# A change to a kernel

A Trainium2 kernel in Tile for eight cores. Each change is traced through the code before it is run; then its result is given, and at the end why.

## The reference

~~~python
import math
import jax, jax.numpy as jnp
from jax import lax
import numpy as np
D_MODEL = 1024
BATCH = 1
SEQ = 2048
DEPTH = 1
SSD_HEAD_DIM = 64
SSD_HEADS = D_MODEL // SSD_HEAD_DIM
D_SSD = SSD_HEADS * SSD_HEAD_DIM
SSD_GROUPS = 2
SSD_HEADS_PER_GROUP = SSD_HEADS // SSD_GROUPS
D_STATE = 128
SSD_CONV = 4
SSD_CHUNK = 128
CONV_DIM = D_SSD + 2 * SSD_GROUPS * D_STATE
GM_HEAD_DIM = 128
GM_HEADS = D_MODEL // GM_HEAD_DIM
D_GM = GM_HEADS * GM_HEAD_DIM
GM_CHUNK = 128
D_MIX = D_SSD + D_GM
N_IN = D_SSD + CONV_DIM + SSD_HEADS + 2 * D_GM
D_FF = ((8 * D_MODEL // 3 + 255) // 256) * 256
FF_CONV = 3
N_MOD = 6
EPS = 1e-6
kernel_name = "hybrid_ssd_gmlp_convffn_adaln"
def rmsnorm(x, g):
    xf = x.astype(jnp.float32)
    y = xf * lax.rsqrt(jnp.mean(xf * xf, axis=-1, keepdims=True) + EPS)
    return (y * g.astype(jnp.float32)).astype(x.dtype)
def causal_dwconv(x, w, b):
    k, ch = w.shape
    y = lax.conv_general_dilated(x, w[:, None, :].astype(x.dtype), window_strides=(1,), padding=[(k - 1, 0)], dimension_numbers=("NWC", "WIO", "NWC"), feature_group_count=ch)
    return y + b.astype(x.dtype)
def ssd_chunked(xh, dt, a, bm, cm):
    bsz, s = xh.shape[:2]
    nc = s // SSD_CHUNK
    chunk = lambda t: t.reshape((bsz, nc, SSD_CHUNK) + t.shape[2:])
    xc = chunk(xh * dt[..., None])
    bc, cc = chunk(bm), chunk(cm)
    a_cs = jnp.cumsum(jnp.moveaxis(chunk(dt * a), 2, -1), axis=-1)
    causal = jnp.tril(jnp.ones((SSD_CHUNK, SSD_CHUNK), dtype=bool))
    seg = jnp.where(causal, a_cs[..., :, None] - a_cs[..., None, :], -jnp.inf)
    cb = jnp.einsum("bclgn,bcsgn->bcgls", cc, bc)
    att = cb[:, :, :, None] * jnp.exp(seg)
    y_diag = jnp.einsum("bcgrls,bcsgrp->bclgrp", att, xc)
    decay_st = jnp.moveaxis(jnp.exp(a_cs[..., -1:] - a_cs), -1, 2)
    states = jnp.einsum("bclgn,bclgrp->bcgrpn", bc, xc * decay_st[..., None])
    chunk_decay = jnp.exp(a_cs[..., -1])
    def step(h, inp):
        st, dec = inp
        return h * dec[..., None, None] + st, h
    h0 = jnp.zeros_like(states[:, 0])
    _, prev = lax.scan(step, h0, (jnp.moveaxis(states, 1, 0), jnp.moveaxis(chunk_decay, 1, 0)))
    prev = jnp.moveaxis(prev, 0, 1)
    decay_out = jnp.moveaxis(jnp.exp(a_cs), -1, 2)
    y_off = jnp.einsum("bclgn,bcgrpn->bclgrp", cc, prev) * decay_out[..., None]
    return (y_diag + y_off).reshape(xh.shape)
def hybrid_mixer(h, w_in, conv_w, conv_b, dt_bias, a_log, d_skip, ssd_norm_g, v_norm_g, ws, bs, gm_out_g, w_out):
    bsz, s, _ = h.shape
    f32 = jnp.float32
    proj = h @ w_in
    z, xbc, dt_raw, gm = jnp.split(proj, [D_SSD, D_SSD + CONV_DIM, D_SSD + CONV_DIM + SSD_HEADS], axis=-1)
    xbc = jax.nn.silu(causal_dwconv(xbc, conv_w, conv_b))
    xs, bm, cm = jnp.split(xbc, [D_SSD, D_SSD + SSD_GROUPS * D_STATE], axis=-1)
    xs = xs.astype(f32).reshape(bsz, s, SSD_GROUPS, SSD_HEADS_PER_GROUP, SSD_HEAD_DIM)
    bm = bm.astype(f32).reshape(bsz, s, SSD_GROUPS, D_STATE)
    cm = cm.astype(f32).reshape(bsz, s, SSD_GROUPS, D_STATE)
    dt = jax.nn.softplus(dt_raw.astype(f32) + dt_bias.astype(f32)).reshape(bsz, s, SSD_GROUPS, SSD_HEADS_PER_GROUP)
    a = -jnp.exp(a_log.astype(f32)).reshape(SSD_GROUPS, SSD_HEADS_PER_GROUP)
    y = ssd_chunked(xs, dt, a, bm, cm) + d_skip.astype(f32).reshape(SSD_GROUPS, SSD_HEADS_PER_GROUP)[..., None] * xs
    gw = SSD_HEADS_PER_GROUP * SSD_HEAD_DIM
    y = y.reshape(bsz, s, SSD_GROUPS, gw) * jax.nn.silu(z.astype(f32)).reshape(bsz, s, SSD_GROUPS, gw)
    y = rmsnorm(y, ssd_norm_g.reshape(SSD_GROUPS, gw)).reshape(bsz, s, D_SSD).astype(h.dtype)
    u, v = jnp.split(jax.nn.gelu(gm, approximate=False), 2, axis=-1)
    v = rmsnorm(v, v_norm_g).reshape(bsz, s // GM_CHUNK, GM_CHUNK, GM_HEADS, GM_HEAD_DIM)
    ws_c = jnp.where(jnp.tril(jnp.ones((GM_CHUNK, GM_CHUNK), dtype=bool)), ws, jnp.zeros_like(ws))
    sv = jnp.einsum("hts,bcshd->bcthd", ws_c, v) + bs.T[:, :, None]
    g_out = rmsnorm(u * sv.reshape(bsz, s, D_GM), gm_out_g)
    return jnp.concatenate([y, g_out], axis=-1) @ w_out
def conv_gated_ffn(h, w_up, conv_w, conv_b, w_down):
    gate, val = jnp.split(h @ w_up, 2, axis=-1)
    gate = causal_dwconv(gate, conv_w, conv_b)
    return (jax.nn.silu(gate) * val) @ w_down
def setup_float32(seed: int = 0) -> dict:
    key = jax.random.key(0)
    ks = jax.random.split(key, 24)
    f32 = jnp.float32
    L = DEPTH
    nrm = lambda k, shape, sc: jax.random.normal(k, shape, f32) * sc
    gain = lambda k, shape: 1.0 + 0.1 * jax.random.normal(k, shape, f32)
    dt0 = jnp.exp(jax.random.uniform(ks[9], (L, SSD_HEADS), f32, math.log(1e-3), math.log(1e-1)))
    return {
        "x": nrm(ks[0], (BATCH, SEQ, D_MODEL), 1.0),
        "c": nrm(ks[1], (BATCH, D_MODEL), 1.0),
        "ada_w": nrm(ks[2], (L, D_MODEL, N_MOD * D_MODEL), 0.5 * D_MODEL ** -0.5),
        "ada_b": nrm(ks[3], (L, N_MOD * D_MODEL), 0.01),
        "norm1_g": gain(ks[4], (L, D_MODEL)),
        "norm2_g": gain(ks[5], (L, D_MODEL)),
        "w_in": nrm(ks[6], (L, D_MODEL, N_IN), D_MODEL ** -0.5),
        "ssd_conv_w": nrm(ks[7], (L, SSD_CONV, CONV_DIM), SSD_CONV ** -0.5),
        "ssd_conv_b": nrm(ks[8], (L, CONV_DIM), 0.01),
        "ssd_dt_bias": dt0 + jnp.log(-jnp.expm1(-dt0)),
        "ssd_a_log": jnp.log(jax.random.uniform(ks[10], (L, SSD_HEADS), f32, 1.0, 16.0)),
        "ssd_d": gain(ks[11], (L, SSD_HEADS)),
        "ssd_norm_g": gain(ks[12], (L, D_SSD)),
        "gm_vnorm_g": gain(ks[13], (L, D_GM)),
        "gm_ws": nrm(ks[14], (L, GM_HEADS, GM_CHUNK, GM_CHUNK), GM_CHUNK ** -0.5),
        "gm_bs": gain(ks[15], (L, GM_HEADS, GM_CHUNK)),
        "gm_out_g": gain(ks[16], (L, D_GM)),
        "w_out": nrm(ks[17], (L, D_MIX, D_MODEL), D_MIX ** -0.5),
        "ff_up": nrm(ks[18], (L, D_MODEL, 2 * D_FF), D_MODEL ** -0.5),
        "ff_conv_w": nrm(ks[19], (L, FF_CONV, D_FF), FF_CONV ** -0.5),
        "ff_conv_b": nrm(ks[20], (L, D_FF), 0.01),
        "ff_down": nrm(ks[21], (L, D_FF, D_MODEL), D_FF ** -0.5),
        "final_g": gain(ks[22], (D_MODEL,)),
    }
def reference_float32(x, c, ada_w, ada_b, norm1_g, norm2_g, w_in, ssd_conv_w, ssd_conv_b, ssd_dt_bias, ssd_a_log, ssd_d, ssd_norm_g, gm_vnorm_g, gm_ws, gm_bs, gm_out_g, w_out, ff_up, ff_conv_w, ff_conv_b, ff_down, final_g):
    c_act = jax.nn.silu(c)
    for l in range(DEPTH):
        mod = (c_act @ ada_w[l] + ada_b[l])[:, None, :]
        sh1, sc1, g1, sh2, sc2, g2 = jnp.split(mod, N_MOD, axis=-1)
        h = rmsnorm(x, norm1_g[l]) * (1 + sc1) + sh1
        x = x + g1 * hybrid_mixer(h, w_in[l], ssd_conv_w[l], ssd_conv_b[l], ssd_dt_bias[l], ssd_a_log[l], ssd_d[l], ssd_norm_g[l], gm_vnorm_g[l], gm_ws[l], gm_bs[l], gm_out_g[l], w_out[l])
        h = rmsnorm(x, norm2_g[l]) * (1 + sc2) + sh2
        x = x + g2 * conv_gated_ffn(h, ff_up[l], ff_conv_w[l], ff_conv_b[l], ff_down[l])
    return rmsnorm(x, final_g)
_drawn_inputs = setup_float32
def setup_float32(seed=0):
    import zlib
    import numpy as np
    out = dict(_drawn_inputs(seed))
    spreads = {}
    factors = {'ada_b': 4.204,
     'ssd_conv_b': 8.0,
     'ssd_d': 3.812,
     'ssd_norm_g': 2.809,
     'gm_vnorm_g': 4.716,
     'gm_bs': 3.466,
     'gm_out_g': 2.724,
     'ff_conv_b': 37.749}
    for name, (base, spread) in spreads.items():
        noise = np.random.default_rng([zlib.crc32(name.encode()), seed]).standard_normal(out[name].shape)
        drawn = base * np.exp(spread * noise) if base else spread * noise
        out[name] = __import__('jax').numpy.asarray(drawn.astype(out[name].dtype))
    for name, factor in factors.items():
        out[name] = (out[name] * factor).astype(out[name].dtype)
    return out
def setup_inputs():
    return {k: jnp.asarray(v).astype(jnp.bfloat16) for k, v in setup_float32(0).items()}
def reference(**inputs):
    out = reference_float32(**{k: v.astype(jnp.float32) for k, v in inputs.items()})
    return jax.tree.map(lambda v: v.astype(jnp.bfloat16), out)
~~~

## The kernel

This version passes the check below. Parts that the changes do not touch are left out, as marked.

~~~python
import numpy as np
import ml_dtypes
import concourse.bass as bass
from concourse.libnrt import ArmIdentity
from concourse.replica_groups import get_dma_mask_from_physical
from concourse import mybir
F32 = mybir.dt.float32
BF = mybir.dt.bfloat16
ACTF = mybir.ActivationFunctionType
ALU = mybir.AluOpType
RG = [list(range(8))]
NARM = 128
EPS = 1e-6
def input_shard_spec():
    eight = ("core_a", "core_b", "hbm")
    return {"c": (None, eight), "ada_w": (None, eight, None)}
def _consts():
    bf = ml_dtypes.bfloat16
    ident = np.eye(128, dtype=np.float32)
    s = np.arange(128)
    negmask = np.where(s[None, :] < s[:, None], -30000.0, 0.0)
    triu = (s[None, :] >= s[:, None]).astype(np.float32)
# ... lines 23 to 46 left out
def kernel(tc, ins, outs):
    nc = tc.nc
    PE, ACT, DVE, POOL, SP = nc.tensor, nc.scalar, nc.vector, nc.gpsimd, nc.sync
# ... lines 50 to 57 left out
    ins = {k: v[tuple(slice(None) for _ in v.shape)] for k, v in ins.items()}
    x_d = ins["x"][0]
    win_d = ins["w_in"][0].rearrange("(ko k) n -> k ko n", k=128)
# ... lines 61 to 64 left out
    PA = {}
# ... lines 66 to 69 left out
    with ExitStack() as st:
        cst = st.enter_context(tc.tile_pool(name="cst", bufs=1))
        ring = st.enter_context(tc.tile_pool(name="ring", bufs=8))
        ps = st.enter_context(tc.tile_pool(name="ps", bufs=6, space=bass.MemoryType.PSUM))
        pt = st.enter_context(tc.tile_pool(name="pt", bufs=2, space=bass.MemoryType.PSUM))
        wk = st.enter_context(tc.tile_pool(name="wk", bufs=3))
        SHARE = {"gT": "g16", "allH": "g16", "hrecv": "g16",
                 "xn": "a4", "yn": "a4", "vg": "b4", "yT": "b4", "vh": "c4", "xn2": "c4",
                 "ada0": "d4", "ada1": "i8", "xw": "d4", "prev": "d4", "uT": "e4", "x2_1": "e4", "go": "f4", "x2_0": "f4",
                 "att": "i8", "x1": "i8", "hT": "hT", "h2T": "hT", "xc": "j4", "gn": "j4",
                 "sz": "sz", "yz": "yz", "dz": "dz", "og0": "a4", "og1": "b4", "og2": "d4", "og3": "j4", "og4": "sz", "og5": "yz", "og6": "dz", "og7": "c4", "xh": "k2", "hsend": "k2", "xhn": "l2", "hsel": "l2", "wsr": "m2", "oc1": "m2", "wsT": "n2", "oc0": "n2",
                 "pay": "q2", "fgb": "q2", "dabs": "o1", "r1": "o1", "dmax": "p1", "dA": "p1"}
        def T(shape, dt, name):
            return cst.tile(shape, dt, name=name, tag=SHARE.get(name, name))
        def PS():
            return ps.tile([128, 512], F32, tag="mm", name="mm")
        def PT():
            return pt.tile([128, 1024], BF, tag="tr", name="tr")
        def PTF():
            return pt.tile([128, 512], F32, tag="tr", name="trf")
        SYNC = mybir.DependencyInfo(mybir.DependencyClass.Sync, mybir.DependencyReason.DATA)
        def after(inst, earlier):
            tc.add_manual_dep(inst.ins, earlier.ins.name, SYNC, reason="dma order")
        cT = T([128, 1], BF, "cT")
        SP.dma_start(out=cT[:], in_=ins["c"].rearrange("o k -> k o"))
        ada0 = T([128, 2048], BF, "ada0")
        ada_src = ins["ada_w"][0]
        SP.dma_start(out=ada0[:], in_=ada_src[:, 0:2048])
        xt = T([128, 2, 1024], BF, "xt")
        SP.dma_start(out=xt[:], in_=x_d[bass.ds(pid * 256, 256), :].rearrange("(c p) d -> p c d", p=128))
        cb = T([128, 512], BF, "cb")
        POOL.dma_start(out=cb[:], in_=d_cb[:, :])
        idb, negm, triu, onesb = cb[:, 0:128], cb[:, 128:256], cb[:, 256:384], cb[:, 384:512]
        xh = T([4, 1024], BF, "xh")
        SP.dma_start(out=xh[:], in_=x_d[bass.ds((pid * 256 + 2044) % 2048, 4), :])
        pcs = T([128, 16], F32, "pcs")
        SP.dma_start(out=pcs[:], in_=d_pc[bass.ds(pid, 1), :].rearrange("o f -> (o f)").partition_broadcast(128))
        prow = T([100, 128], BF, "prow")
        adab = T([48, 128], BF, "adab")
        POOL.dma_start(out=adab[:], in_=ins["ada_b"].flatten().rearrange("(a b) -> a b", b=128))
        off = 0
        pofs = {}
        for nm, n in (("norm1_g", 8), ("norm2_g", 8), ("ssd_conv_w", 48), ("ssd_conv_b", 12), ("ssd_norm_g", 8), ("gm_vnorm_g", 8), ("gm_out_g", 8)):
            src = ins[nm]
            fl = src.flatten().rearrange("(a b) -> a b", b=128)
            POOL.dma_start(out=prow[off:off + n, :], in_=fl)
            pofs[nm] = off
            off += n
        hp = T([16, 3], BF, "hp")
        for i, nm in enumerate(("ssd_dt_bias", "ssd_a_log", "ssd_d")):
            POOL.dma_start(out=hp[:, i:i + 1], in_=ins[nm].rearrange("o h -> h o"))
        f16 = T([16, 96 + 128 + 8 + 128], F32, "f16")
        POOL.dma_start(out=f16[:], in_=d_f16[:, :])
        e3, s2, j8, ones16 = f16[:, 0:96], f16[:, 96:224], f16[:, 224:232], f16[:, 232:360]
        hist = []
        def paced(out, in_, depth=2):
            d = SP.dma_start(out=out, in_=in_)
            if len(hist) >= depth:
                after(d, hist[-depth])
            hist.append(d)
            return d
        def slab(src, c0, n, ko=8):
            t = ring.tile([128, 4096], BF, tag="w", name="w")
            v = t[:, 0:ko * n].rearrange("p (ko n) -> p ko n", ko=ko)
            paced(v, src[:, :, c0:c0 + n])
            return v
        def slabk(src, k0, nk):
            t = ring.tile([128, 4096], BF, tag="w", name="w")
            v = t[:, 0:nk * 1024].rearrange("p (ko n) -> p ko n", ko=nk)
            paced(v, src[:, k0:k0 + nk, :])
            return v
        mhalf = T([128, 2], F32, "mhalf")
        DVE.memset(mhalf[:], -0.5)
        cact = T([128, 1], BF, "cact")
        ACT.activation(cact[:], cT[:], ACTF.Silu)
        modT = T([128, 48], F32, "modT")
        abT = T([128, 48], F32, "abT")
        q = PT()
        PE.transpose(q[:, 0:48], adab[:], idb[0:48, 0:48])
        DVE.tensor_copy(out=abT[:], in_=q[:, 0:48])
        def mods_send(j0, j1, nm, ada):
            n = j1 - j0
            p = PS()
            for j in range(j0, j1):
                PE.matmul(p[:, j - j0:j - j0 + 1], ada[:, (j - j0) * 128:(j - j0 + 1) * 128], cact[:], start=True, stop=True)
            a = T([128, n], F32, "moda" + nm)
            DVE.tensor_copy(out=a[:], in_=p[:, 0:n])
            rcv = T([128, 8, n], F32, "modr" + nm)
            with tc.collective(replica_groups=RG, shared_outs=[rcv[:]], sems=1) as cc:
                inc = cc.remote_dma_broadcast_einops(rcv[:], a[:], remote_sem=cc.sems[0], repeat="R p f -> S p R f")
                cc.wait_inc(cc.sems[0], inc, acquire=[rcv[:]])
                trig = cc.last_trigger
            return rcv, trig
        def mods_sum(j0, j1, rcv):
            n = j1 - j0
            DVE.tensor_reduce(out=modT[:, j0:j1], in_=rcv[:].rearrange("p r j -> p j r"), axis=mybir.AxisListType.X, op=ALU.add)
            DVE.tensor_tensor(out=modT[:, j0:j1], in0=modT[:, j0:j1], in1=abT[:, j0:j1], op=ALU.add)
        wx = [slab(win_d, 1024, 512)]
        dtin = T([128, 8, 16], BF, "dtin")
        SP.dma_start(out=dtin[:], in_=win_d[:, :, 2560:2576])
        rcv0, trig0 = mods_send(0, 16, "0", ada0)
        mods_sum(0, 16, rcv0)
        hist.append(trig0)
        for c0 in (2048, 1536):
            wx.append(slab(win_d, c0, 512))
        for d in hist[-2:]:
            after(d, trig0)
        idf = T([128, 128], F32, "idf")
        SP.dma_start(out=idf[:], in_=d_id[:, :])
        selt = T([96, 24 * 128], BF, "selt")
        paced(selt[:], d_sel[:, :])
        wz = [slab(win_d, 0, 512), slab(win_d, 512, 512)]
        wsr = T([128, 8, 128], BF, "wsr")
        paced(wsr[:], ins["gm_ws"][0].rearrange("h t s -> t h s"))
        bsb = T([128, 8, 128], BF, "bsb")
        paced(bsb[:].rearrange("p h t -> p (h t)"), ins["gm_bs"].flatten().partition_broadcast(128))
        wv = [slab(win_d, 3600, 512), slab(win_d, 4112, 512)]
        ada1 = T([128, 4096], BF, "ada1")
# ... lines 188 to 190 left out
        SP.dma_start(out=prow2[0:66, :], in_=ins["ff_conv_w"].flatten().rearrange("(a b) -> a b", b=128))
        SP.dma_start(out=prow2[66:88, :], in_=ins["ff_conv_b"].flatten().rearrange("(a b) -> a b", b=128))
# ... lines 193 to 195 left out
        DVE.tensor_copy(out=pp[:], in_=q[:, 0:100])
        def P_(nm, j):
            return pp[:, pofs[nm] + j:pofs[nm] + j + 1]
        def rstd_tok(ss, n, name):
            r = T([ss.shape[0], n], F32, name)
            t = T([ss.shape[0], n], F32, name + "t")
            DVE.tensor_scalar(out=t[:], in0=ss, scalar1=1.0 / 1024.0, scalar2=EPS, op0=ALU.mult, op1=ALU.add)
            POOL.tensor_tensor(out=r[:], in0=t[:], in1=mhalf[0:ss.shape[0], 0:n], op=ALU.pow)
            return r
        ssx = T([128, 2], F32, "ssx")
        ssh = T([4, 1], F32, "ssh")
        junk = T([128, 1024], BF, "junk")
        for c in range(2):
            ACT.activation(junk[:], xt[:, c, :], ACTF.Square, accum_out=ssx[:, c:c + 1])
        ACT.activation(junk[0:4, :], xh[:], ACTF.Square, accum_out=ssh[:])
        rx = rstd_tok(ssx[:], 2, "rx")
        rh = rstd_tok(ssh[:], 1, "rh")
# ... lines 213 to 216 left out
        DVE.tensor_scalar(out=xhn[:], in0=xh[:], scalar1=rh[:], scalar2=None, op0=ALU.mult)
        A1 = T([128, 8], F32, "A1")
        DVE.scalar_tensor_tensor(out=A1[:], in0=modT[:, 8:16], scalar=1.0, in1=pp[:, 0:8], op0=ALU.add, op1=ALU.mult)
        hT = T([128, 8, 260], BF, "hT")
# ... lines 221 to 229 left out
        def halo(dst, src, nrow, A, sh):
            q = PT()
            for k in range(8):
                PE.transpose(q[:, k * nrow:(k + 1) * nrow], src[:, k * 128:(k + 1) * 128], idb[0:nrow, 0:nrow])
            t = T([128, 8, nrow], F32, "halo%d" % nrow)
            DVE.tensor_tensor(out=t[:], in0=q[:, 0:8 * nrow].rearrange("p (k n) -> p k n", k=8), in1=A.unsqueeze(2).to_broadcast([128, 8, nrow]), op=ALU.mult)
            DVE.tensor_tensor(out=t[:], in0=t[:], in1=sh.unsqueeze(2).to_broadcast([128, 8, nrow]), op=ALU.add)
            DVE.tensor_scalar(out=dst, in0=t[:], scalar1=pcs[:, 8:9], scalar2=None, op0=ALU.mult)
# ... lines 238 to 243 left out
        DVE.tensor_copy(out=hpf[:], in_=hp[:])
# ... lines 245 to 247 left out
        DVE.tensor_copy(out=h96[:], in_=q[0:96, 0:3])
        rD = T([16, 8], F32, "rD")
        DVE.tensor_scalar(out=rD[:], in0=j8, scalar1=hpf[:, 2:3], scalar2=None, op0=ALU.mult)
        q = PTF()
        PE.matmul(q[:, 0:8], s2, rD[:], start=True, stop=True)
        Dc = T([128, 8], F32, "Dc")
        DVE.tensor_copy(out=Dc[:], in_=q[:, 0:8])
# ... lines 255 to 257 left out
        dabs = T([96, 256], F32, "dabs")
        ACT.activation(dabs[:], p[0:96, 0:256], ACTF.Abs, bias=h96[:, 0:1])
        dmax = T([96, 256], F32, "dmax")
        DVE.tensor_scalar(out=dmax[:], in0=p[0:96, 0:256], scalar1=h96[:, 0:1], scalar2=0.0, op0=ALU.add, op1=ALU.max)
        ACT.activation(dabs[:], dabs[:], ACTF.Exp, scale=-1.0)
        ACT.activation(dabs[:], dabs[:], ACTF.Ln, bias=1.0)
        eA = T([96, 1], F32, "eA")
        ACT.activation(eA[:], h96[:, 1:2], ACTF.Exp)
        dt96 = T([96, 256], F32, "dt96")
        DVE.tensor_tensor(out=dt96[:], in0=dabs[:], in1=dmax[:], op=ALU.add)
        dA = T([96, 256], F32, "dA")
        DVE.tensor_scalar(out=dA[:], in0=dt96[:], scalar1=eA[:], scalar2=-1.0, op0=ALU.mult, op1=ALU.mult)
# ... lines 270 to 274 left out
        asp = T([96, 256], BF, "asp")
        hb = T([96, 256], BF, "hb")
        r1 = T([96, 256], F32, "r1")
        DVE.tensor_copy(out=hb[:], in_=acs[:])
        DVE.tensor_tensor(out=r1[:], in0=acs[:], in1=hb[:], op=ALU.subtract)
        DVE.tensor_copy(out=asp[0:32, :], in_=hb[0:32, :])
        hb2 = T([96, 256], BF, "hb2")
        DVE.tensor_copy(out=hb2[:], in_=r1[:])
        DVE.tensor_copy(out=asp[32:64, :], in_=hb2[32:64, :])
        DVE.tensor_tensor(out=r1[:], in0=r1[:], in1=hb2[:], op=ALU.subtract)
        DVE.tensor_copy(out=asp[64:96, :], in_=r1[64:96, :])
        aspn = T([96, 256], BF, "aspn")
        DVE.tensor_scalar(out=aspn[:], in0=asp[:], scalar1=-1.0, scalar2=None, op0=ALU.mult)
# ... lines 288 to 292 left out
        DVE.tensor_copy(out=tokd[:].rearrange("p a b h -> p (a b h)"), in_=q[:, 0:64])
# ... lines 294 to 299 left out
        DVE.tensor_copy(out=atot[:].rearrange("p a h -> p (a h)"), in_=q[:, 0:32])
        eat = T([128, 2, 16], F32, "eat")
        ACT.activation(eat[:], atot[:], ACTF.Exp)
        wst = T([128, 2, 16], F32, "wst")
        DVE.tensor_tensor(out=wst[:], in0=atot[:], in1=tokd[:, :, 1, :], op=ALU.subtract)
        ACT.activation(wst[:], wst[:], ACTF.Exp)
        DVE.tensor_tensor(out=wst[:], in0=wst[:], in1=tokd[:, :, 0, :], op=ALU.mult)
        cs = T([128, 12, 256], BF, "cs")
        def xbc_tile(j):
            p = PS()
            w = wx[{0: 0, 1: 2, 2: 1}[j // 4]]
            o = (j % 4) * 128
            for k in range(8):
                PE.matmul(p[:, 0:260], w[:, k, o:o + 128], hT[:, k, :], start=(k == 0), stop=(k == 7))
            acc = wk.tile([128, 256], F32, tag="t1", name="cacc", bufs=4)
            ACT.activation(acc[:], p[:, 1:257], ACTF.Identity, bias=P_("ssd_conv_b", j), scale=P_("ssd_conv_w", j))
            for t in range(1, 4):
                DVE.scalar_tensor_tensor(out=acc[:], in0=p[:, 1 + t:257 + t], scalar=P_("ssd_conv_w", 12 * t + j), in1=acc[:], op0=ALU.mult, op1=ALU.add)
            ACT.activation(cs[:, j, :], acc[:], ACTF.Silu)
        for j in (0, 1, 2, 3, 8, 9, 10, 11, 4, 5, 6, 7):
            xbc_tile(j)
        xc = T([128, 2, 16, 64], BF, "xc")
        xw = T([128, 2, 16, 64], BF, "xw")
        Bt = T([128, 2, 2, 128], BF, "Bt")
# ... lines 324 to 338 left out
        for g in range(2):
# ... lines 340 to 342 left out
            tS = wk.tile([128, 512], F32, tag="x2k", name="tS", bufs=3)
# ... lines 344 to 347 left out
        DVE.tensor_tensor(out=pay[:, 512:528], in0=atot[:, 0, :], in1=atot[:, 1, :], op=ALU.add)
        allH = T([128, 8, 528], F32, "allH")
        with tc.collective(replica_groups=RG, shared_outs=[allH[:]], sems=1) as cc:
            inc = cc.remote_dma_broadcast_einops(allH[:], pay[:], remote_sem=cc.sems[0], repeat="R p f -> S p R f")
            cc.wait_inc(cc.sems[0], inc, acquire=[allH[:]])
        sz = T([128, 8, 256], BF, "sz")
        for j in range(8):
            p = PS()
            for k in range(8):
                PE.matmul(p[:, 0:256], wz[j // 4][:, k, (j % 4) * 128:(j % 4) * 128 + 128], hT[:, k, 4:260], start=(k == 0), stop=(k == 7))
            ACT.activation(sz[:, j, :], p[:, 0:256], ACTF.Silu)
        vg = T([128, 2, 1024], BF, "vg")
        for hf in range(2):
            for c in range(2):
                p = PS()
                for k in range(8):
                    PE.matmul(p[:], hT[:, k, 4 + 128 * c:132 + 128 * c], wv[hf][:, k, 0:512], start=(k == 0), stop=(k == 7))
                ACT.activation(vg[:, c, 512 * hf:512 * hf + 512], p[:], ACTF.Gelu)
        uT = T([128, 8, 256], BF, "uT")
        for j in range(8):
            p = PS()
            for k in range(8):
                PE.matmul(p[:, 0:256], wu[j // 4][:, k, (j % 4) * 128:(j % 4) * 128 + 128], hT[:, k, 4:260], start=(k == 0), stop=(k == 7))
            ACT.activation(uT[:, j, :], p[:, 0:256], ACTF.Gelu)
        wo = [slabk(wout_d, 8, 4), slabk(wout_d, 12, 4), slabk(wout_d, 0, 4), slabk(wout_d, 4, 4)]
        rcv1, _ = mods_send(16, 48, "1", ada1)
        mods_sum(16, 48, rcv1)
        cbt = T([128, 2, 2, 128], BF, "cbt")
# ... lines 376 to 380 left out
        DVE.tensor_copy(out=cbt[:].rearrange("p a b n -> p (a b n)"), in_=p[:])
        att = T([128, 2, 16, 128], BF, "att")
        for c in range(2):
            for h4 in range(4):
                p = PS()
                PE.matmul(p[:], aspn[:, 128 * c:128 * c + 128], selt[:, h4 * 512:(h4 + 1) * 512], start=True, stop=False)
                PE.matmul(p[:], idb, negm.unsqueeze(1).to_broadcast([128, 4, 128]), start=False, stop=False)
                for i in range(4):
                    h = 4 * h4 + i
                    PE.matmul(p[:, i * 128:(i + 1) * 128], selt[:, h * 128:(h + 1) * 128], asp[:, 128 * c:128 * c + 128], start=False, stop=(i == 3))
                ex = wk.tile([128, 4, 128], BF, tag="t1", name="ex", bufs=4)
                ACT.activation(ex[:].rearrange("p a b -> p (a b)"), p[:], ACTF.Exp)
                DVE.tensor_tensor(out=att[:, c, 4 * h4:4 * h4 + 4, :], in0=ex[:], in1=cbt[:, c, h4 // 2, :].unsqueeze(1).to_broadcast([128, 4, 128]), op=ALU.mult)
        yz = T([128, 8, 256], BF, "yz")
        dz = T([128, 8, 256], BF, "dz")
        for j in range(8):
            p = PS()
            PE.matmul(p[:, 0:256], selt[:, 2048 + j * 128:2048 + (j + 1) * 128], asp[:], start=True, stop=True)
            e = wk.tile([128, 256], BF, tag="s5", name="edz", bufs=4)
            ACT.activation(e[:], p[:, 0:256], ACTF.Exp)
            POOL.tensor_tensor(out=dz[:, j, :], in0=e[:], in1=sz[:, j, :], op=ALU.mult)
        for j in range(8):
            p = PS()
            for c in range(2):
                for hh in range(2):
                    PE.matmul(p[64 * hh:64 * hh + 64, 128 * c:128 * c + 128], xc[:, c, 2 * j + hh, :], att[:, c, 2 * j + hh, :], start=True, stop=True)
            yl = wk.tile([128, 256], F32, tag="t1", name="yl", bufs=4)
            DVE.scalar_tensor_tensor(out=yl[:], in0=cs[:, j, :], scalar=Dc[:, j:j + 1], in1=p[:, 0:256], op0=ALU.mult, op1=ALU.add)
            POOL.tensor_tensor(out=yz[:, j, :], in0=yl[:], in1=sz[:, j, :], op=ALU.mult)
        wsT = T([128, 8, 128], BF, "wsT")
        q = PT()
        for h in range(8):
            PE.transpose(q[:, h * 128:(h + 1) * 128], wsr[:, h, :], idb)
        DVE.tensor_tensor(out=wsT[:], in0=q[:].rearrange("p (h t) -> p h t", h=8), in1=triu.unsqueeze(1).to_broadcast([128, 8, 128]), op=ALU.mult)
# ... lines 415 to 419 left out
        for c in range(2):
            DVE.tensor_scalar(out=vh[:, c, :], in0=vg[:, c, :], scalar1=rv[:, c:c + 1], scalar2=None, op0=ALU.mult)
        go = T([128, 8, 256], BF, "go")
        def featsq(p, src, first, last):
            sq = wk.tile([128, 256], BF, tag="sq", name="sq", bufs=3)
            ACT.activation(sq[:], src, ACTF.Square)
            PE.matmul(p[:, 0:256], onesb, sq[:], start=first, stop=last)
        def featnorm_rstd(p, nfeat):
            r = wk.tile([128, 256], F32, tag="rr", name="rr", bufs=2)
            tmp = wk.tile([128, 256], F32, tag="t1", name="rt", bufs=4)
            DVE.tensor_scalar(out=tmp[:], in0=p[:, 0:256], scalar1=1.0 / nfeat, scalar2=EPS, op0=ALU.mult, op1=ALU.add)
            ACT.activation(r[:], tmp[:], ACTF.Ln)
            ACT.activation(r[:], r[:], ACTF.Exp, scale=-0.5)
            return r
        pg = PS()
        for h in range(8):
            p = PS()
            for c in range(2):
                PE.matmul(p[:, 128 * c:128 * c + 128], vh[:, c, 128 * h:128 * h + 128], wsT[:, h, :], start=True, stop=True)
            t = wk.tile([128, 256], BF, tag="s5", name="gt", bufs=4)
            DVE.scalar_tensor_tensor(out=t[:].rearrange("p (c t) -> p c t", c=2), in0=p[:, 0:256].rearrange("p (c t) -> p c t", c=2), scalar=P_("gm_vnorm_g", h), in1=bsb[:, h, :].unsqueeze(1).to_broadcast([128, 2, 128]), op0=ALU.mult, op1=ALU.add)
            DVE.tensor_tensor(out=go[:, h, :], in0=t[:], in1=uT[:, h, :], op=ALU.mult)
            featsq(pg, go[:, h, :], h == 0, h == 7)
        rg = featnorm_rstd(pg, 1024.0)
        gn = T([128, 8, 256], BF, "gn")
        for h in range(8):
            DVE.scalar_tensor_tensor(out=gn[:, h, :], in0=go[:, h, :], scalar=P_("gm_out_g", h), in1=rg[:], op0=ALU.mult, op1=ALU.mult)
        Ew = T([128, 8, 16], F32, "Ew")
        tm = T([128, 8, 16], F32, "tm")
        DVE.tensor_tensor(out=tm[:], in0=allH[:, :, 512:528], in1=pcs[:, 0:8].unsqueeze(2).to_broadcast([128, 8, 16]), op=ALU.mult)
# ... lines 450 to 454 left out
        DVE.tensor_tensor(out=Wb[:], in0=Ew[:], in1=pcs[:, 0:8].unsqueeze(2).to_broadcast([128, 8, 16]), op=ALU.mult)
        allHb = allH[:].rearrange("p r f -> p (r f)").bitcast(BF).rearrange("p (r f) -> p r f", r=8)
        p0, p1 = PS(), PS()
        for r in range(7):
            hs = wk.tile([128, 1024], BF, tag="x2k", name="hs", bufs=3)
# ... lines 460 to 464 left out
        for i, pp_ in enumerate((p0, p1)):
            ACT.copy(prev[:, 0, 512 * i:512 * i + 512], pp_[:])
            tS = wk.tile([128, 512], F32, tag="x2k", name="tS", bufs=3)
            DVE.tensor_tensor(out=tS[:].rearrange("p (h d) -> p h d", h=8), in0=pp_[:].rearrange("p (h d) -> p h d", h=8), in1=eat[:, 0, 8 * i:8 * i + 8].unsqueeze(2).to_broadcast([128, 8, 64]), op=ALU.mult)
            DVE.tensor_tensor(out=prev[:, 1, 512 * i:512 * i + 512], in0=tS[:], in1=S0[:, 512 * i:512 * i + 512], op=ALU.add)
        yT = T([128, 8, 256], BF, "yT")
        pgs = [PS(), PS()]
        for j in range(8):
            p = PS()
            for c in range(2):
                PE.matmul(p[:, 128 * c:128 * c + 128], prev[:, c, 128 * j:128 * j + 128], cs[:, 10 + j // 4, 128 * c:128 * c + 128], start=True, stop=True)
            t = wk.tile([128, 256], BF, tag="s5", name="yo", bufs=4)
            DVE.tensor_tensor(out=t[:], in0=p[:, 0:256], in1=dz[:, j, :], op=ALU.mult)
            DVE.tensor_tensor(out=yT[:, j, :], in0=t[:], in1=yz[:, j, :], op=ALU.add)
            featsq(pgs[j // 4], yT[:, j, :], j % 4 == 0, j % 4 == 3)
        yn = T([128, 8, 256], BF, "yn")
        for g in range(2):
            r = featnorm_rstd(pgs[g], 512.0)
            for j in range(4 * g, 4 * g + 4):
                DVE.scalar_tensor_tensor(out=yn[:, j, :], in0=yT[:, j, :], scalar=P_("ssd_norm_g", j), in1=r[:], op0=ALU.mult, op1=ALU.mult)
        modb = T([128, 48], BF, "modb")
        DVE.tensor_copy(out=modb[:, 16:48], in_=modT[:, 16:48])
        def rowbc(j0, name):
            t = T([128, 1024], BF, name)
            for hf in range(2):
                p = PS()
                for k in range(4):
                    kk = 4 * hf + k
                    PE.matmul(p[:, k * 128:(k + 1) * 128], modb[:, j0 + kk:j0 + kk + 1].to_broadcast([128, 128]), idb, start=True, stop=True)
                ACT.copy(t[:, 512 * hf:512 * hf + 512], p[:])
            return t
        g1b = rowbc(16, "g1b")
        g2b = rowbc(40, "g2b")
        A2 = T([128, 8], F32, "A2")
        DVE.scalar_tensor_tensor(out=A2[:], in0=modT[:, 32:40], scalar=1.0, in1=pp[:, 8:16], op0=ALU.add, op1=ALU.mult)
# ... lines 500 to 502 left out
        DVE.tensor_copy(out=pp2[:], in_=q[:, 0:88])
# ... lines 504 to 514 left out
        for i in range(11):
            t = ring.tile([128, 4096], BF, tag="w", name="w")
# ... lines 517 to 521 left out
        POOL.dma_start(out=fgb[:], in_=ins["final_g"].partition_broadcast(128))
# ... lines 523 to 526 left out
        hrecv = T([2, 8, 1024], BF, "hrecv")
        for c in (1, 0):
            for hf in range(2):
                s_ = slice(512 * hf, 512 * hf + 512)
                t = wk.tile([128, 512], F32, tag="x2k", name="xo", bufs=3)
# ... lines 532 to 554 left out
        DVE.tensor_copy(out=hsel[:], in_=hrecv[:, bass.ds((pidv + 7) % 8, 1), :].rearrange("p o f -> p (o f)"))
        halo(h2T[:, :, 2:4], hsel, 2, A2[:], modT[:, 24:32])
        gT = T([128, 22, 256], BF, "gT")
        NV = 6
        vals = {}
        def val_mm(j):
            p = PS()
            for k in range(8):
                PE.matmul(p[:, 0:256], ups[j // 2][:, k, 1, (j % 2) * 128:(j % 2) * 128 + 128], h2T[:, k, 4:260], start=(k == 0), stop=(k == 7))
            return p
        for j in range(NV):
            p = val_mm(j)
            v = wk.tile([128, 256], BF, tag="ve%d" % j, name="ve", bufs=1)
            ACT.copy(v[:], p[:, 0:256])
            vals[j] = v[:]
        for j in range(22):
# ... lines 571 to 574 left out
            acc = wk.tile([128, 256], F32, tag="t1", name="cacc", bufs=4)
# ... lines 576 to 578 left out
            sg = wk.tile([128, 256], BF, tag="s5", name="sg", bufs=4)
# ... lines 580 to 587 left out
        for ci, c in enumerate((1, 0)):
# ... lines 589 to 594 left out
            for hf in range(2):
                s_ = slice(512 * hf, 512 * hf + 512)
                t = wk.tile([128, 512], F32, tag="x2k", name="xo", bufs=3)
# ... lines 598 to 622 left out
~~~

## The check

Each version is built for the chip and then run in the instruction-level simulator with its race detector on. The run must end, and the outputs must be finite and agree with the reference within bounds. A version can fail by a data race, a semaphore race, a deadlock, NaN or inf, wrong values, a read of memory that it has not written, or a refusal by the build. The simulator fills memory that was never written with NaN and refuses most reads of bytes that still belong to an earlier tile. Tile gives a tile its slot at its first write; tiles of one tag take their slots in the order in which the code first writes them, while other ready work may be reordered; a deadlock over slots is found when the kernel is built.

## Change 1, to the kernel above

~~~diff
--- before.py
+++ after.py
@@ -73,7 +73,7 @@
         ps = st.enter_context(tc.tile_pool(name="ps", bufs=6, space=bass.MemoryType.PSUM))
         pt = st.enter_context(tc.tile_pool(name="pt", bufs=2, space=bass.MemoryType.PSUM))
         wk = st.enter_context(tc.tile_pool(name="wk", bufs=3))
-        SHARE = {"gT": "g16", "allH": "g16", "hrecv": "g16",
+        SHARE = {"junk2": "j2", "g2b": "j2", "gT": "g16", "allH": "g16", "hrecv": "g16",
                  "xn": "a4", "yn": "a4", "vg": "b4", "yT": "b4", "vh": "c4", "xn2": "c4",
                  "ada0": "d4", "ada1": "i8", "xw": "d4", "prev": "d4", "uT": "e4", "x2_1": "e4", "go": "f4", "x2_0": "f4",
                  "att": "i8", "x1": "i8", "hT": "hT", "h2T": "hT", "xc": "j4", "gn": "j4",
@@ -88,6 +88,9 @@
         def PTF():
             return pt.tile([128, 512], F32, tag="tr", name="trf")
         SYNC = mybir.DependencyInfo(mybir.DependencyClass.Sync, mybir.DependencyReason.DATA)
+        NOSYNC = mybir.DependencyInfo(mybir.DependencyClass.NoSync, mybir.DependencyReason.DATA)
+        def order(inst, earlier):
+            tc.add_manual_dep(inst.ins, earlier.ins.name, NOSYNC, reason="order")
         def after(inst, earlier):
             tc.add_manual_dep(inst.ins, earlier.ins.name, SYNC, reason="dma order")
         cT = T([128, 1], BF, "cT")
@@ -109,10 +112,14 @@
         POOL.dma_start(out=adab[:], in_=ins["ada_b"].flatten().rearrange("(a b) -> a b", b=128))
         off = 0
         pofs = {}
+        late = []
+        def late_dma(out, in_):
+            late.append((out, in_))
         for nm, n in (("norm1_g", 8), ("norm2_g", 8), ("ssd_conv_w", 48), ("ssd_conv_b", 12), ("ssd_norm_g", 8), ("gm_vnorm_g", 8), ("gm_out_g", 8)):
             src = ins[nm]
             fl = src.flatten().rearrange("(a b) -> a b", b=128)
-            POOL.dma_start(out=prow[off:off + n, :], in_=fl)
+            pdma = POOL.dma_start if nm in ("norm1_g", "ssd_conv_w", "ssd_conv_b") else late_dma
+            pdma(out=prow[off:off + n, :], in_=fl)
             pofs[nm] = off
             off += n
         hp = T([16, 3], BF, "hp")
@@ -144,9 +151,6 @@
         ACT.activation(cact[:], cT[:], ACTF.Silu)
         modT = T([128, 48], F32, "modT")
         abT = T([128, 48], F32, "abT")
-        q = PT()
-        PE.transpose(q[:, 0:48], adab[:], idb[0:48, 0:48])
-        DVE.tensor_copy(out=abT[:], in_=q[:, 0:48])
         def mods_send(j0, j1, nm, ada):
             n = j1 - j0
             p = PS()
@@ -164,21 +168,28 @@
             n = j1 - j0
             DVE.tensor_reduce(out=modT[:, j0:j1], in_=rcv[:].rearrange("p r j -> p j r"), axis=mybir.AxisListType.X, op=ALU.add)
             DVE.tensor_tensor(out=modT[:, j0:j1], in0=modT[:, j0:j1], in1=abT[:, j0:j1], op=ALU.add)
-        wx = [slab(win_d, 1024, 512)]
+        wx0 = ring.tile([128, 4096], BF, tag="w", name="w")
+        wx = [wx0[:].rearrange("p (ko n) -> p ko n", ko=8)]
         dtin = T([128, 8, 16], BF, "dtin")
         SP.dma_start(out=dtin[:], in_=win_d[:, :, 2560:2576])
+        SP.dma_start(out=wx[0][:, :, 0:256], in_=win_d[:, :, 1024:1280])
         rcv0, trig0 = mods_send(0, 16, "0", ada0)
+        q = PT()
+        PE.transpose(q[:, 0:48], adab[:], idb[0:48, 0:48])
+        DVE.tensor_copy(out=abT[:], in_=q[:, 0:48])
         mods_sum(0, 16, rcv0)
         hist.append(trig0)
-        for c0 in (2048, 1536):
-            wx.append(slab(win_d, c0, 512))
-        for d in hist[-2:]:
-            after(d, trig0)
+        after(paced(wx[0][:, :, 256:512], win_d[:, :, 1280:1536]), trig0)
+        for o_, i_ in late:
+            SP.dma_start(out=o_, in_=i_)
+        wz = [slab(win_d, 0, 512)]
+        wx.append(slab(win_d, 2048, 512))
+        wx.append(slab(win_d, 1536, 512))
         idf = T([128, 128], F32, "idf")
         SP.dma_start(out=idf[:], in_=d_id[:, :])
         selt = T([96, 24 * 128], BF, "selt")
         paced(selt[:], d_sel[:, :])
-        wz = [slab(win_d, 0, 512), slab(win_d, 512, 512)]
+        wz.append(slab(win_d, 512, 512))
         wsr = T([128, 8, 128], BF, "wsr")
         paced(wsr[:], ins["gm_ws"][0].rearrange("h t s -> t h s"))
         bsb = T([128, 8, 128], BF, "bsb")
@@ -205,8 +216,9 @@
         ssx = T([128, 2], F32, "ssx")
         ssh = T([4, 1], F32, "ssh")
         junk = T([128, 1024], BF, "junk")
-        for c in range(2):
-            ACT.activation(junk[:], xt[:, c, :], ACTF.Square, accum_out=ssx[:, c:c + 1])
+        junk2 = T([128, 1024], BF, "junk2")
+        ACT.activation(junk[:], xt[:, 0, :], ACTF.Square, accum_out=ssx[:, 0:1])
+        DVE.scalar_tensor_tensor(out=junk2[:], in0=xt[:, 1, :], scalar=1.0, in1=xt[:, 1, :], op0=ALU.mult, op1=ALU.mult, accum_out=ssx[:, 1:2])
         ACT.activation(junk[0:4, :], xh[:], ACTF.Square, accum_out=ssh[:])
         rx = rstd_tok(ssx[:], 2, "rx")
         rh = rstd_tok(ssh[:], 1, "rh")
@@ -259,7 +271,8 @@
         ACT.activation(dabs[:], p[0:96, 0:256], ACTF.Abs, bias=h96[:, 0:1])
         dmax = T([96, 256], F32, "dmax")
         DVE.tensor_scalar(out=dmax[:], in0=p[0:96, 0:256], scalar1=h96[:, 0:1], scalar2=0.0, op0=ALU.add, op1=ALU.max)
-        ACT.activation(dabs[:], dabs[:], ACTF.Exp, scale=-1.0)
+        pre6 = ACT.preload_act_table_set("natural_log_exp_and_others")
+        order(ACT.activation(dabs[:], dabs[:], ACTF.Exp, scale=-1.0), pre6)
         ACT.activation(dabs[:], dabs[:], ACTF.Ln, bias=1.0)
         eA = T([96, 1], F32, "eA")
         ACT.activation(eA[:], h96[:, 1:2], ACTF.Exp)
@@ -302,7 +315,7 @@
         ACT.activation(eat[:], atot[:], ACTF.Exp)
         wst = T([128, 2, 16], F32, "wst")
         DVE.tensor_tensor(out=wst[:], in0=atot[:], in1=tokd[:, :, 1, :], op=ALU.subtract)
-        ACT.activation(wst[:], wst[:], ACTF.Exp)
+        wst_exp = ACT.activation(wst[:], wst[:], ACTF.Exp)
         DVE.tensor_tensor(out=wst[:], in0=wst[:], in1=tokd[:, :, 0, :], op=ALU.mult)
         cs = T([128, 12, 256], BF, "cs")
         def xbc_tile(j):
@@ -315,9 +328,19 @@
             ACT.activation(acc[:], p[:, 1:257], ACTF.Identity, bias=P_("ssd_conv_b", j), scale=P_("ssd_conv_w", j))
             for t in range(1, 4):
                 DVE.scalar_tensor_tensor(out=acc[:], in0=p[:, 1 + t:257 + t], scalar=P_("ssd_conv_w", 12 * t + j), in1=acc[:], op0=ALU.mult, op1=ALU.add)
-            ACT.activation(cs[:, j, :], acc[:], ACTF.Silu)
-        for j in (0, 1, 2, 3, 8, 9, 10, 11, 4, 5, 6, 7):
-            xbc_tile(j)
+            order(ACT.activation(cs[:, j, :], acc[:], ACTF.Silu), wst_exp)
+        sz = T([128, 8, 256], BF, "sz")
+        def z_tile(j):
+            p = PS()
+            for k in range(8):
+                PE.matmul(p[:, 0:256], wz[j // 4][:, k, (j % 4) * 128:(j % 4) * 128 + 128], hT[:, k, 4:260], start=(k == 0), stop=(k == 7))
+            order(ACT.activation(sz[:, j, :], p[:, 0:256], ACTF.Silu), wst_exp)
+        xo = (0, 1, 2, 3, 8, 9, 10, 11, 4, 5, 6, 7)
+        for i in range(4):
+            xbc_tile(xo[i])
+        for i in range(8):
+            z_tile(i)
+            xbc_tile(xo[4 + i])
         xc = T([128, 2, 16, 64], BF, "xc")
         xw = T([128, 2, 16, 64], BF, "xw")
         Bt = T([128, 2, 2, 128], BF, "Bt")
@@ -350,12 +373,43 @@
         with tc.collective(replica_groups=RG, shared_outs=[allH[:]], sems=1) as cc:
             inc = cc.remote_dma_broadcast_einops(allH[:], pay[:], remote_sem=cc.sems[0], repeat="R p f -> S p R f")
             cc.wait_inc(cc.sems[0], inc, acquire=[allH[:]])
-        sz = T([128, 8, 256], BF, "sz")
+        rcv1, _ = mods_send(16, 48, "1", ada1)
+        mods_sum(16, 48, rcv1)
+        cbt = T([128, 2, 2, 128], BF, "cbt")
+        p = PS()
+        for c in range(2):
+            for g in range(2):
+                o = (2 * c + g) * 128
+                PE.matmul(p[:, o:o + 128], cs[:, 8 + g, 128 * c:128 * c + 128], cs[:, 10 + g, 128 * c:128 * c + 128], start=True, stop=True)
+        DVE.tensor_copy(out=cbt[:].rearrange("p a b n -> p (a b n)"), in_=p[:])
+        att = T([128, 2, 16, 128], BF, "att")
+        for c in range(2):
+            for h4 in range(4):
+                p = PS()
+                PE.matmul(p[:], aspn[:, 128 * c:128 * c + 128], selt[:, h4 * 512:(h4 + 1) * 512], start=True, stop=False)
+                for i in range(4):
+                    h = 4 * h4 + i
+                    PE.matmul(p[:, i * 128:(i + 1) * 128], selt[:, h * 128:(h + 1) * 128], asp[:, 128 * c:128 * c + 128], start=False, stop=(i == 3))
+                ex = wk.tile([128, 4, 128], BF, tag="t1", name="ex", bufs=4)
+                ACT.activation(ex[:].rearrange("p a b -> p (a b)"), p[:], ACTF.Exp)
+                POOL.affine_select(out=ex[:], in_=ex[:], pattern=[[0, 4], [1, 128]], compare_op=ALU.is_ge, fill=0.0, base=0, channel_multiplier=-1)
+                DVE.tensor_tensor(out=att[:, c, 4 * h4:4 * h4 + 4, :], in0=ex[:], in1=cbt[:, c, h4 // 2, :].unsqueeze(1).to_broadcast([128, 4, 128]), op=ALU.mult)
+        yz = T([128, 8, 256], BF, "yz")
+        dz = T([128, 8, 256], BF, "dz")
         for j in range(8):
             p = PS()
-            for k in range(8):
-                PE.matmul(p[:, 0:256], wz[j // 4][:, k, (j % 4) * 128:(j % 4) * 128 + 128], hT[:, k, 4:260], start=(k == 0), stop=(k == 7))
-            ACT.activation(sz[:, j, :], p[:, 0:256], ACTF.Silu)
+            PE.matmul(p[:, 0:256], selt[:, 2048 + j * 128:2048 + (j + 1) * 128], asp[:], start=True, stop=True)
+            e = wk.tile([128, 256], BF, tag="s5", name="edz", bufs=4)
+            ACT.activation(e[:], p[:, 0:256], ACTF.Exp)
+            DVE.tensor_tensor(out=dz[:, j, :], in0=e[:], in1=sz[:, j, :], op=ALU.mult)
+        def ydiag(j):
+            p = PS()
+            for c in range(2):
+                for hh in range(2):
+                    PE.matmul(p[64 * hh:64 * hh + 64, 128 * c:128 * c + 128], xc[:, c, 2 * j + hh, :], att[:, c, 2 * j + hh, :], start=True, stop=True)
+            yl = wk.tile([128, 256], BF, tag="yl", name="yl", bufs=3)
+            DVE.scalar_tensor_tensor(out=yl[:], in0=cs[:, j, :], scalar=Dc[:, j:j + 1], in1=p[:, 0:256], op0=ALU.mult, op1=ALU.add)
+            DVE.tensor_tensor(out=yz[:, j, :], in0=yl[:], in1=sz[:, j, :], op=ALU.mult)
         vg = T([128, 2, 1024], BF, "vg")
         for hf in range(2):
             for c in range(2):
@@ -363,50 +417,16 @@
                 for k in range(8):
                     PE.matmul(p[:], hT[:, k, 4 + 128 * c:132 + 128 * c], wv[hf][:, k, 0:512], start=(k == 0), stop=(k == 7))
                 ACT.activation(vg[:, c, 512 * hf:512 * hf + 512], p[:], ACTF.Gelu)
+                ydiag(2 * hf + c)
         uT = T([128, 8, 256], BF, "uT")
         for j in range(8):
             p = PS()
             for k in range(8):
                 PE.matmul(p[:, 0:256], wu[j // 4][:, k, (j % 4) * 128:(j % 4) * 128 + 128], hT[:, k, 4:260], start=(k == 0), stop=(k == 7))
             ACT.activation(uT[:, j, :], p[:, 0:256], ACTF.Gelu)
+            if j % 2 == 0:
+                ydiag(4 + j // 2)
         wo = [slabk(wout_d, 8, 4), slabk(wout_d, 12, 4), slabk(wout_d, 0, 4), slabk(wout_d, 4, 4)]
-        rcv1, _ = mods_send(16, 48, "1", ada1)
-        mods_sum(16, 48, rcv1)
-        cbt = T([128, 2, 2, 128], BF, "cbt")
-        p = PS()
-        for c in range(2):
-            for g in range(2):
-                o = (2 * c + g) * 128
-                PE.matmul(p[:, o:o + 128], cs[:, 8 + g, 128 * c:128 * c + 128], cs[:, 10 + g, 128 * c:128 * c + 128], start=True, stop=True)
-        DVE.tensor_copy(out=cbt[:].rearrange("p a b n -> p (a b n)"), in_=p[:])
-        att = T([128, 2, 16, 128], BF, "att")
-        for c in range(2):
-            for h4 in range(4):
-                p = PS()
-                PE.matmul(p[:], aspn[:, 128 * c:128 * c + 128], selt[:, h4 * 512:(h4 + 1) * 512], start=True, stop=False)
-                PE.matmul(p[:], idb, negm.unsqueeze(1).to_broadcast([128, 4, 128]), start=False, stop=False)
-                for i in range(4):
-                    h = 4 * h4 + i
-                    PE.matmul(p[:, i * 128:(i + 1) * 128], selt[:, h * 128:(h + 1) * 128], asp[:, 128 * c:128 * c + 128], start=False, stop=(i == 3))
-                ex = wk.tile([128, 4, 128], BF, tag="t1", name="ex", bufs=4)
-                ACT.activation(ex[:].rearrange("p a b -> p (a b)"), p[:], ACTF.Exp)
-                DVE.tensor_tensor(out=att[:, c, 4 * h4:4 * h4 + 4, :], in0=ex[:], in1=cbt[:, c, h4 // 2, :].unsqueeze(1).to_broadcast([128, 4, 128]), op=ALU.mult)
-        yz = T([128, 8, 256], BF, "yz")
-        dz = T([128, 8, 256], BF, "dz")
-        for j in range(8):
-            p = PS()
-            PE.matmul(p[:, 0:256], selt[:, 2048 + j * 128:2048 + (j + 1) * 128], asp[:], start=True, stop=True)
-            e = wk.tile([128, 256], BF, tag="s5", name="edz", bufs=4)
-            ACT.activation(e[:], p[:, 0:256], ACTF.Exp)
-            POOL.tensor_tensor(out=dz[:, j, :], in0=e[:], in1=sz[:, j, :], op=ALU.mult)
-        for j in range(8):
-            p = PS()
-            for c in range(2):
-                for hh in range(2):
-                    PE.matmul(p[64 * hh:64 * hh + 64, 128 * c:128 * c + 128], xc[:, c, 2 * j + hh, :], att[:, c, 2 * j + hh, :], start=True, stop=True)
-            yl = wk.tile([128, 256], F32, tag="t1", name="yl", bufs=4)
-            DVE.scalar_tensor_tensor(out=yl[:], in0=cs[:, j, :], scalar=Dc[:, j:j + 1], in1=p[:, 0:256], op0=ALU.mult, op1=ALU.add)
-            POOL.tensor_tensor(out=yz[:, j, :], in0=yl[:], in1=sz[:, j, :], op=ALU.mult)
         wsT = T([128, 8, 128], BF, "wsT")
         q = PT()
         for h in range(8):
@@ -420,17 +440,20 @@
         for c in range(2):
             DVE.tensor_scalar(out=vh[:, c, :], in0=vg[:, c, :], scalar1=rv[:, c:c + 1], scalar2=None, op0=ALU.mult)
         go = T([128, 8, 256], BF, "go")
-        def featsq(p, src, first, last):
+        def featsq(p, col, src, first, last):
             sq = wk.tile([128, 256], BF, tag="sq", name="sq", bufs=3)
             ACT.activation(sq[:], src, ACTF.Square)
-            PE.matmul(p[:, 0:256], onesb, sq[:], start=first, stop=last)
-        def featnorm_rstd(p, nfeat):
-            r = wk.tile([128, 256], F32, tag="rr", name="rr", bufs=2)
-            tmp = wk.tile([128, 256], F32, tag="t1", name="rt", bufs=4)
-            DVE.tensor_scalar(out=tmp[:], in0=p[:, 0:256], scalar1=1.0 / nfeat, scalar2=EPS, op0=ALU.mult, op1=ALU.add)
-            ACT.activation(r[:], tmp[:], ACTF.Ln)
-            ACT.activation(r[:], r[:], ACTF.Exp, scale=-0.5)
-            return r
+            for c in range(2):
+                PE.matmul(p[:, col + c:col + c + 1], sq[:, 128 * c:128 * c + 128], onesb[:, 0:1], start=first, stop=last)
+        def featnorm_rstd(p, col, nfeat, nm):
+            t = T([128, 2], F32, nm + "t")
+            r = T([128, 2], F32, nm)
+            DVE.tensor_scalar(out=t[:], in0=p[:, col:col + 2], scalar1=1.0 / nfeat, scalar2=EPS, op0=ALU.mult, op1=ALU.add)
+            POOL.tensor_tensor(out=r[:], in0=t[:], in1=mhalf[:], op=ALU.pow)
+            b = PTF()
+            for c in range(2):
+                PE.matmul(b[:, 128 * c:128 * c + 128], r[:, c:c + 1].to_broadcast([128, 128]), idf[:], start=True, stop=True)
+            return b
         pg = PS()
         for h in range(8):
             p = PS()
@@ -439,11 +462,11 @@
             t = wk.tile([128, 256], BF, tag="s5", name="gt", bufs=4)
             DVE.scalar_tensor_tensor(out=t[:].rearrange("p (c t) -> p c t", c=2), in0=p[:, 0:256].rearrange("p (c t) -> p c t", c=2), scalar=P_("gm_vnorm_g", h), in1=bsb[:, h, :].unsqueeze(1).to_broadcast([128, 2, 128]), op0=ALU.mult, op1=ALU.add)
             DVE.tensor_tensor(out=go[:, h, :], in0=t[:], in1=uT[:, h, :], op=ALU.mult)
-            featsq(pg, go[:, h, :], h == 0, h == 7)
-        rg = featnorm_rstd(pg, 1024.0)
+            featsq(pg, 0, go[:, h, :], h == 0, h == 7)
+        rg = featnorm_rstd(pg, 0, 1024.0, "rg")
         gn = T([128, 8, 256], BF, "gn")
         for h in range(8):
-            DVE.scalar_tensor_tensor(out=gn[:, h, :], in0=go[:, h, :], scalar=P_("gm_out_g", h), in1=rg[:], op0=ALU.mult, op1=ALU.mult)
+            DVE.scalar_tensor_tensor(out=gn[:, h, :], in0=go[:, h, :], scalar=P_("gm_out_g", h), in1=rg[:, 0:256], op0=ALU.mult, op1=ALU.mult)
         Ew = T([128, 8, 16], F32, "Ew")
         tm = T([128, 8, 16], F32, "tm")
         DVE.tensor_tensor(out=tm[:], in0=allH[:, :, 512:528], in1=pcs[:, 0:8].unsqueeze(2).to_broadcast([128, 8, 16]), op=ALU.mult)
@@ -468,7 +491,7 @@
             DVE.tensor_tensor(out=tS[:].rearrange("p (h d) -> p h d", h=8), in0=pp_[:].rearrange("p (h d) -> p h d", h=8), in1=eat[:, 0, 8 * i:8 * i + 8].unsqueeze(2).to_broadcast([128, 8, 64]), op=ALU.mult)
             DVE.tensor_tensor(out=prev[:, 1, 512 * i:512 * i + 512], in0=tS[:], in1=S0[:, 512 * i:512 * i + 512], op=ALU.add)
         yT = T([128, 8, 256], BF, "yT")
-        pgs = [PS(), PS()]
+        pgs = PS()
         for j in range(8):
             p = PS()
             for c in range(2):
@@ -476,12 +499,12 @@
             t = wk.tile([128, 256], BF, tag="s5", name="yo", bufs=4)
             DVE.tensor_tensor(out=t[:], in0=p[:, 0:256], in1=dz[:, j, :], op=ALU.mult)
             DVE.tensor_tensor(out=yT[:, j, :], in0=t[:], in1=yz[:, j, :], op=ALU.add)
-            featsq(pgs[j // 4], yT[:, j, :], j % 4 == 0, j % 4 == 3)
+            featsq(pgs, 2 * (j // 4), yT[:, j, :], j % 4 == 0, j % 4 == 3)
         yn = T([128, 8, 256], BF, "yn")
         for g in range(2):
-            r = featnorm_rstd(pgs[g], 512.0)
+            r = featnorm_rstd(pgs, 2 * g, 512.0, "ry%d" % g)
             for j in range(4 * g, 4 * g + 4):
-                DVE.scalar_tensor_tensor(out=yn[:, j, :], in0=yT[:, j, :], scalar=P_("ssd_norm_g", j), in1=r[:], op0=ALU.mult, op1=ALU.mult)
+                DVE.scalar_tensor_tensor(out=yn[:, j, :], in0=yT[:, j, :], scalar=P_("ssd_norm_g", j), in1=r[:, 0:256], op0=ALU.mult, op1=ALU.mult)
         modb = T([128, 48], BF, "modb")
         DVE.tensor_copy(out=modb[:, 16:48], in_=modT[:, 16:48])
         def rowbc(j0, name):
~~~

### Trace

1. The hunks in order.
- SHARE gains tag j2 for junk2 and g2b.
- `order` adds a NoSync edge.
- The prow loads of norm2_g, ssd_norm_g, gm_vnorm_g and gm_out_g move from POOL to SP, after trig0.
- The abT transpose moves after `mods_send`.
- wx[0] loads in two halves. wz[0] takes its ring slot before the other two wx slabs.
- The second square sum of x goes to DVE with an accumulator.
- An activation table preload is added, with ordering of Silu after `wst_exp`.
- z_tile is interleaved with xbc_tile.
- mods 1, cbt, att, dz and yz move earlier. `affine_select` replaces the negm matmul. yl becomes BF under its own tag. Two POOL multiplies become DVE multiplies.
- featsq writes single columns of one PSUM tile; featnorm_rstd uses pow and a broadcast matmul; pgs becomes one tile.

2. j2: junk2 and g2b are both [128,1024] BF, 2048 bytes. junk2 has no reader and is written long before g2b. g2b already held 2048 bytes, so nothing grows here. wk loses "rr" (2 × 1024 bytes) and gains "yl" (3 × 512 bytes), and six [128,2] F32 tiles are added. On net nothing grows.

3. Are prow's bytes still written before the transpose? All seven slices receive a DMA: three at once and four from `late`, all traced before the later pp copy reads q[:, 0:100]. The offsets are computed in the same loop, so pofs is unchanged, and the row ranges are disjoint. The abT producer still precedes `mods_sum(0, 16, rcv0)`. These close.

4. wx[0]: columns 0:256 come from 1024:1280 and columns 256:512 from 1280:1536, together the old slab. The list is still [1024, 2048, 1536], so `{0: 0, 1: 2, 2: 1}` selects the same weights. Ring first writes run wx0, wz0, wx1, wx2, wz1, wv0, wv1, and the rest, partly left out. A ninth tile would wait for wx0, which frees after xbc tiles 0 to 3. Those need no ninth slab. Slot wz0 frees after z tiles 0 to 3, which come before any use of wo. No cycle appears in the printed lines.

5. Moved blocks: sz is now written by z_tile before dz and yz read it. ada1 is read by `mods_send(16, 48, "1", ada1)` before att first writes tag i8, so the i8 order ada1, att, x1 holds. ydiag(0..3) runs in the vg loop, and ydiag(4 + j // 2) at j = 0, 2, 4, 6 gives 4, 5, 6, 7. All eight yz rows are written. xc and cs exist already.

6. Does the mask agree? `affine_select` tests l − s ≥ 0 with partition s and free index l, and negm masked l < s. The tile is SBUF, legal for POOL. The exponent is no longer pushed to −30000 before Exp, so for l < s the value acs[l] − acs[s] is positive and can be large. With a up to 16 and dt near 0.1 over 128 steps it may exceed 88, and Exp may give inf in ex. The select fills 0.0 in exactly those positions before att reads them. If the select replaces values, the inf does not reach att. Whether the run stops at an intermediate inf is not settled by the stated output test. This stays a possible, data-dependent fault.

7. The att group in PSUM: aspn's matmul has start=True over all 512 columns, and the four per-head matmuls add with start=False. One start per bank. The removed negm matmul was a middle member, so the group remains sound.

8. The new featsq. Its lines are `for c in range(2):` and `PE.matmul(p[:, col + c:col + c + 1], sq[:, 128 * c:128 * c + 128], onesb[:, 0:1], start=first, stop=last)`. Output is 128 partitions by one column, all four quadrants. Columns 0 and 1 of pg are two open groups in one 2 KiB bank. The Trainium skill's PSUM page states that a first matmul clears the written bits of the whole bank over the quadrants it writes, not only of its own columns, and that two open groups there cannot both use it.

9. Trips by hand for pg:
- h=0, c=0: start=True clears the bank, writes S0[0] into column 0, bit 0 set.
- h=0, c=1: start=True clears the bank again, bit 0 included; column 1 = S1[0], bit 1 set. Column 0 still holds S0[0], bit clear.
- h=1, c=0: start=False, bit 0 clear, so column 0 is overwritten with S0[1].
- h=1, c=1: bit 1 set, column 1 = S1[0] + S1[1].
- h=4: both columns add.
- h=7: column 0 = S0[1..7], seven tiles; column 1 has all eight.

Does any other order save column 0? If the two starts swapped, column 1 would lose its first term. The chains cannot run one after the other in full, since sq has three buffers and each is read by both columns.

10. The same for pgs. At j=0 column 1's start clears column 0's bit, so column 0 ends with j=1..3. At j=4 column 2 starts, clearing bits of 0 and 1, but their groups ended at j=3 and the data is kept. Then column 3's start clears column 2's bit, and column 2 ends with j=5..7. Tokens of c=0 therefore lose one of four tiles in each group.

11. Size of the error: the divisors 1024 and 512 are unchanged. With similar tile energies, rstd for c=0 is high by sqrt(8/7), about 7%, in gn, and by sqrt(4/3), about 15%, in yn. gm_out_g and ssd_norm_g are scaled up by about 2.7 and 2.8, so the mixer is a sizeable part of x, and half of the tokens carry the error. Final normalisation does not remove it, because only the mixer term is scaled.

12. The rest of featnorm_rstd: r is [128 tokens, 2] F32, and `r[:, c:c + 1].to_broadcast([128, 128])` against idf gives r[n] in column n on every partition. Both starts there are one-matmul groups over disjoint columns, so nothing accumulates and the cleared bits do no harm. b sits in pt and only DVE reads it, as the sole PSUM input of each instruction. This closes.

13. Weighing: on a chip the overwritten first term in pg and pgs happens on every schedule and leaves finite numbers. The unmasked Exp is the competing risk and depends on data and on how intermediates are judged. No printed line shows a deadlock or a refusal by the build. The forecast is wrong values, from the second `start=first` in one bank.

Verdict before the run: it gives wrong values (chance of passing: 4 in 100).

### Result

The version produced NaN or inf.

~~~text
concourse.bass_interp.WorkerFailure: Worker process crashed during simulation: 1 (exit code 1), 2 (exit code 1), 3 (exit code 1), 4 (exit code 1), 5 (exit code 1), 6 (exit code 1), 7 (exit code 1), 8 (exit code 1)
Worker 1 raised bass_rust.NonfiniteError: dt.float32@mm_739_set:[[512, 128], [1, 512]]_acted has 3311 nonfinite elements, 5.05218505859375%
(The other workers' errors are in this exception's `raised`, and on stderr.)
~~~

## Why change 1 failed

Another version passed the same check. Against the failing version:

~~~diff
--- before.py
+++ after.py
@@ -389,10 +389,10 @@
                 PE.matmul(p[:], aspn[:, 128 * c:128 * c + 128], selt[:, h4 * 512:(h4 + 1) * 512], start=True, stop=False)
                 for i in range(4):
                     h = 4 * h4 + i
-                    PE.matmul(p[:, i * 128:(i + 1) * 128], selt[:, h * 128:(h + 1) * 128], asp[:, 128 * c:128 * c + 128], start=False, stop=(i == 3))
+                    PE.matmul(p[:, i * 128:(i + 1) * 128], selt[:, h * 128:(h + 1) * 128], asp[:, 128 * c:128 * c + 128], start=False, stop=False)
+                PE.matmul(p[:], idb, negm.unsqueeze(1).to_broadcast([128, 4, 128]), start=False, stop=True)
                 ex = wk.tile([128, 4, 128], BF, tag="t1", name="ex", bufs=4)
                 ACT.activation(ex[:].rearrange("p a b -> p (a b)"), p[:], ACTF.Exp)
-                POOL.affine_select(out=ex[:], in_=ex[:], pattern=[[0, 4], [1, 128]], compare_op=ALU.is_ge, fill=0.0, base=0, channel_multiplier=-1)
                 DVE.tensor_tensor(out=att[:, c, 4 * h4:4 * h4 + 4, :], in0=ex[:], in1=cbt[:, c, h4 // 2, :].unsqueeze(1).to_broadcast([128, 4, 128]), op=ALU.mult)
         yz = T([128, 8, 256], BF, "yz")
         dz = T([128, 8, 256], BF, "dz")
@@ -444,7 +444,7 @@
             sq = wk.tile([128, 256], BF, tag="sq", name="sq", bufs=3)
             ACT.activation(sq[:], src, ACTF.Square)
             for c in range(2):
-                PE.matmul(p[:, col + c:col + c + 1], sq[:, 128 * c:128 * c + 128], onesb[:, 0:1], start=first, stop=last)
+                PE.matmul(p[:, col + c:col + c + 1], sq[:, 128 * c:128 * c + 128], onesb[:, 0:1], start=(first and c == 0), stop=(last and c == 1))
         def featnorm_rstd(p, col, nfeat, nm):
             t = T([128, 2], F32, nm + "t")
             r = T([128, 2], F32, nm)
@@ -499,7 +499,7 @@
             t = wk.tile([128, 256], BF, tag="s5", name="yo", bufs=4)
             DVE.tensor_tensor(out=t[:], in0=p[:, 0:256], in1=dz[:, j, :], op=ALU.mult)
             DVE.tensor_tensor(out=yT[:, j, :], in0=t[:], in1=yz[:, j, :], op=ALU.add)
-            featsq(pgs, 2 * (j // 4), yT[:, j, :], j % 4 == 0, j % 4 == 3)
+            featsq(pgs, 2 * (j // 4), yT[:, j, :], j == 0, j == 7)
         yn = T([128, 8, 256], BF, "yn")
         for g in range(2):
             r = featnorm_rstd(pgs, 2 * g, 512.0, "ry%d" % g)
~~~

The message reports nonfinite values in the activated read of an `mm` PSUM tile of shape [128, 512]: 3311 of 65536, which is the printed 5.05%. The message names no instruction, but among the printed ACT reads of a full 512-column `mm` tile, `ACT.activation(ex[:]..., p[:], ACTF.Exp)` is the only one whose input the repair changes; the `Gelu` of `vg` and the copies into `prev` and the `rowbc` tiles depend on none of its hunks.

Change 1 dropped the `negm` matmul, so Exp sees acs[l] − acs[s] unmasked. `dA` is dt96 times eA times −1, hence acs falls along the chunk. The exponent is at most about 0 for l ≥ s but positive for l < s. With a up to 16 and dt near 0.1, 128 steps reach about 205, and fp32 Exp overflows near 88.7. Only masked positions can overflow. `POOL.affine_select` would fill them with 0.0, but it runs after the activation.

The check lists "NaN or inf" as a failure, and the message shows that the simulator raises it on an intermediate value.

In hunk 1 of the repair the `negm` matmul returns as the last member of the group, adding −30000 before Exp, and `affine_select` goes. That cures the overflow. Hunks 2 and 3 remove another fault, which this message does not report.

The ScalarE page gives Exp of +inf as +inf and names no fault. On a chip, only the checker objects to this overflow, since the later select is written to replace those elements; not run.

The trace in hindsight. Step 6 went wrong in its ending. It found the cause: "Exp may give inf in ex". It then said "Whether the run stops at an intermediate inf is not settled by the stated output test". The check also lists "NaN or inf" as a failure of its own, without limiting it to the outputs, and the run shows that an intermediate inf is enough.

The step also left the size as "may exceed 88", although its own numbers, 16 × 0.1 × 128, give about 205. Overflow at some masked positions was thus to be expected.

Step 13 then ranked this as "the competing risk" behind featsq and forecast wrong values, although the `att` loop comes before the `featsq` calls in the code; the verdict therefore named the wrong kind of failure.

Steps 8 to 10 hold: a second `start=first` in one bank clears the first column's bits. That fault is real by the PSUM page, but the message does not report it. The passing version does not have it: hunks 2 and 3 start only once per bank, so the later columns find clear bits and overwrite.

To carry over. When a mask moves from before an Exp to after it, bound the unmasked exponent with the input ranges: past about 88.7 in fp32 the intermediate inf alone fails a check that also watches values on the way.
